# A change to a kernel

A Trainium2 kernel in Tile for eight cores. Each change is traced through the code before it is run; then its result is given, and at the end why.

## The inputs

From the reference program:

~~~python
D_MODEL = 1024
BATCH = 1
SEQ = 1024
DEPTH = 2
CTX_LEN = 256
GRID_W = 64
N_MIXERS = 2
EPS = 1e-6
N_MOD = 6
POOL_WINDOWS = (2, 4, 8, 16)
POOL_GROUPS = 4
POOL_GROUP_DIM = D_MODEL // POOL_GROUPS
MLSTM_HEADS = 8
MLSTM_V_DIM = D_MODEL // MLSTM_HEADS
MLSTM_QK_DIM = MLSTM_V_DIM // 2
MLSTM_QK_WIDTH = MLSTM_HEADS * MLSTM_QK_DIM
MLSTM_V_WIDTH = MLSTM_HEADS * MLSTM_V_DIM
MLSTM_IN_WIDTH = 2 * MLSTM_QK_WIDTH + 2 * MLSTM_V_WIDTH + 4 * MLSTM_HEADS
MLSTM_CHUNK = 64
D_FF = ((8 * D_MODEL // 3 + 255) // 256) * 256
CONV_K = 3
N_POOL_LAYERS = (DEPTH + 1) // 2
N_MLSTM_LAYERS = DEPTH // 2
kernel_name = 'hybrid_pool_mlstm_dit_block'
_drawn_inputs = setup_float32
def setup_float32(seed: int = 0) -> dict:
    key = jax.random.key(0)
    ks = jax.random.split(key, 20)
    nrm = jax.random.normal
    f32 = jnp.float32
    b_gate = jnp.concatenate([0.1 * nrm(ks[10], (N_MLSTM_LAYERS, 2 * MLSTM_HEADS), f32),
                              3.0 + 0.5 * nrm(ks[11], (N_MLSTM_LAYERS, 2 * MLSTM_HEADS), f32)], axis=-1)
    return {
        'x': nrm(ks[0], (BATCH, SEQ, D_MODEL), f32),
        'c': nrm(ks[1], (BATCH, D_MODEL), f32),
        'ctx': nrm(ks[2], (BATCH, CTX_LEN, D_MODEL), f32),
        'c_ctx': nrm(ks[3], (D_MODEL,), f32),
        'mod_w': nrm(ks[4], (DEPTH, D_MODEL, N_MOD * D_MODEL), f32) * D_MODEL ** -0.5,
        'mod_b': 0.02 * nrm(ks[5], (DEPTH, N_MOD * D_MODEL), f32),
        'norm_g': 1.0 + 0.05 * nrm(ks[6], (DEPTH, 4, D_MODEL), f32),
        'pool_w': nrm(ks[7], (N_POOL_LAYERS, POOL_GROUPS, POOL_GROUP_DIM, POOL_GROUP_DIM), f32) * POOL_GROUP_DIM ** -0.5,
        'pool_scale': 1.0 + 0.05 * nrm(ks[8], (N_POOL_LAYERS, D_MODEL), f32),
        'mlstm_w_in': nrm(ks[9], (N_MLSTM_LAYERS, D_MODEL, MLSTM_IN_WIDTH), f32) * D_MODEL ** -0.5,
        'mlstm_b_gate': b_gate,
        'mlstm_conv_w': nrm(ks[12], (N_MLSTM_LAYERS, CONV_K, CONV_K, 1, 2 * MLSTM_QK_WIDTH), f32) / CONV_K,
        'mlstm_conv_b': 0.02 * nrm(ks[13], (N_MLSTM_LAYERS, 2 * MLSTM_QK_WIDTH), f32),
        'mlstm_w_out': nrm(ks[14], (N_MLSTM_LAYERS, MLSTM_V_WIDTH, D_MODEL), f32) * MLSTM_V_WIDTH ** -0.5,
        'ffn_w_in': nrm(ks[15], (DEPTH, D_MODEL, 2 * D_FF), f32) * D_MODEL ** -0.5,
        'ffn_conv_w': nrm(ks[16], (DEPTH, CONV_K, CONV_K, 1, D_FF), f32) / CONV_K,
        'ffn_conv_b': 0.02 * nrm(ks[17], (DEPTH, D_FF), f32),
        'ffn_w_out': nrm(ks[18], (DEPTH, D_FF, D_MODEL), f32) * D_FF ** -0.5,
    }
def setup_float32(seed=0):
    import zlib
    import numpy as np
    out = dict(_drawn_inputs(seed))
    spreads = {}
    factors = {'ctx': 2.817, 'mlstm_conv_b': 5.006, 'ffn_conv_b': 5.22}
    for name, (base, spread) in spreads.items():
        noise = np.random.default_rng([zlib.crc32(name.encode()), seed]).standard_normal(out[name].shape)
        drawn = base * np.exp(spread * noise) if base else spread * noise
        out[name] = jnp.asarray(drawn.astype(out[name].dtype))
    for name, factor in factors.items():
        out[name] = (out[name] * factor).astype(out[name].dtype)
    return out
def setup_inputs():
    return {k: jnp.asarray(v).astype(jnp.bfloat16) for k, v in setup_float32(0).items()}
~~~

## The kernel

This version passes the check below. Parts that the changes do not touch are left out, as marked.

~~~python
import contextlib
import numpy as np
from concourse import mybir
import concourse.bass as bass
from concourse.replica_groups import get_cc_xor_peer_info
bf16 = mybir.dt.bfloat16
f32 = mybir.dt.float32
AF = mybir.ActivationFunctionType
ALU = mybir.AluOpType
GROUPS = [list(range(8))]
EPS = 1e-6
FW = (128, 128, 96)
FOFF = (0, 128, 256)
def input_shard_spec():
    s8 = ("core_a", "core_b", "hbm")
    return {
        "x": (None, s8, None),
        "mod_w": (None, None, s8),
        "mod_b": (None, s8),
        "ffn_conv_w": (None, None, None, None, s8),
        "ffn_conv_b": (None, s8),
    }
def _pool_matrix(n, win):
    pos = np.arange(n)
    lo = np.clip(pos - win // 2, 0, n)
    hi = np.clip(pos - win // 2 + win, 0, n)
    m = np.zeros((n, n), np.float32)
    for t in range(n):
        m[lo[t]:hi[t], t] = np.float32(1.0) / np.float32(hi[t] - lo[t])
        m[t, t] -= 1.0
    return m
# ... lines 32 to 73 left out
def kernel(tc, ins, outs):
    nc = tc.nc
    with contextlib.ExitStack() as st:
        _body(tc, nc, ins, outs, st)
def _body(tc, nc, ins, outs, st):
# ... lines 79 to 82 left out
    ET = mybir.EngineType
    st.enter_context(tc.manual_schedule(engines={ET.PE, ET.Activation}))
    def T(shape, dt, name, tag=None):
        return pool.tile(shape, dt, name=name, tag=tag or name)
    def W(shape, dt, name):
        return (work1 if name in ("th", "zz", "sq", "yg") else work).tile(shape, dt, name=name, tag=name)
    def PS(name="ps"):
        return psum.tile([128, 512], f32, name=name, tag="bank")
    def after(dma, inst):
        tc.add_manual_dep(
            dma.ins, inst.ins.name,
            mybir.DependencyInfo(mybir.DependencyClass.Sync, mybir.DependencyReason.DATA),
            reason="prefetch order")
    def coll(out, in_, stream=None, **kw):
        with tc.collective(replica_groups=GROUPS, shared_outs=[out], sems=1, stream=stream) as cc:
            (sem,) = cc.sems
            n = cc.remote_dma_broadcast_einops(out, in_, remote_sem=sem, **kw)
            cc.wait_inc(sem, n, acquire=[out])
    def coll_pieces(outs_, ins_, stream, **kw):
        with tc.collective(replica_groups=GROUPS, shared_outs=outs_, sems=len(outs_), stream=stream) as cc:
            n = [cc.remote_dma_broadcast_einops(o, i, remote_sem=sem, **kw)
                 for o, i, sem in zip(outs_, ins_, cc.sems)]
            for o, k, sem in zip(outs_, n, cc.sems):
                cc.wait_inc(sem, k, acquire=[o])
    mm = nc.tensor.matmul
    def warm(n):
        p = PS()
        for i in range(n):
            mm(p[:], lhsT=cb[:, 0:128], rhs=cb[:, 128:640], start=True, stop=True)
    act = nc.scalar.activation
    V = nc.vector
# ... lines 114 to 117 left out
    def table(name):
        nc.scalar.preload_act_table_set(name)
    EXPLN, SILU, EXPTANH = "natural_log_exp_and_others", "silu_and_others", "exp_and_others"
# ... lines 121 to 125 left out
    modw = [T([128, 8, 768], bf16, "modw0", "modw"), None]
# ... lines 127 to 129 left out
    xt = T([128, 1024], bf16, "xt")
# ... lines 131 to 146 left out
    poolw = T([128, 4, 2, 256], bf16, "poolw")
# ... lines 148 to 166 left out
    wvog = T([128, 8, 260], bf16, "wvog")
    mcr = T([9, 128], bf16, "mcr")
    mcb = T([1, 128], bf16, "mcb")
# ... lines 170 to 175 left out
    for g in range(4):
        nc.sync.dma_start(out=bgate[:, g:g + 1],
                          in_=ins["mlstm_b_gate"][0:1, bass.ds(pid + 8 * g, 1)].to_broadcast([128, 1]))
    def load_mlstm(gate):
        ds = [nc.sync.dma_start(out=cb[:, 640:2048], in_=cb_d[:, 640:2048]),
              nc.sync.dma_start(out=cf[:], in_=cf_d[:, :]),
              nc.sync.dma_start(out=wqk[:, :, 0:64], in_=mwi[:, :, bass.ds(pid * 64, 64)]),
              nc.sync.dma_start(out=wqk[:, :, 64:128], in_=mwi[:, :, bass.ds(pid * 64 + 512, 64)]),
              nc.sync.dma_start(out=wvog[:, :, 0:128], in_=mwi[:, :, bass.ds(pid * 128 + 1024, 128)]),
              nc.sync.dma_start(out=wvog[:, :, 128:256], in_=mwi[:, :, bass.ds(pid * 128 + 2048, 128)])]
        for g in range(4):
            nc.sync.dma_start(out=wvog[:, :, 256 + g:257 + g], in_=mwi[:, :, bass.ds(pid + (3072 + 8 * g), 1)])
        for d in ds:
            after(d, gate)
# ... lines 190 to 194 left out
    V.memset(one1[:], 1.0)
    half1 = T([1, 512], bf16, "half1")
    V.memset(half1[:], 0.5)
    gpx = [T([128, 18, 66], bf16, "gpx%d" % i) for i in range(3)]
    gpc = [T([128, 258], bf16, "gpc%d" % i) for i in range(3)]
    for i in range(3):
        nc.gpsimd.memset(gpx[i][:], 0.0)
        nc.gpsimd.memset(gpc[i][:], 0.0)
    table(EXPLN)
    p = PS()
# ... lines 205 to 207 left out
    act(ce[:], cT, AF.Exp, scale=-1.0)
    V.tensor_scalar(ce[:], ce[:], 1.0, None, op0=ALU.add)
    V.reciprocal(ce[:], ce[:])
    sT = T([128, 8, 2], bf16, "sT")
# ... lines 212 to 217 left out
    def mod_vectors(l):
        p = PS()
        for i in range(6):
            for k in range(8):
                mm(p[:, 2 * i:2 * i + 2], lhsT=modw[l][:, k, 128 * i:128 * i + 128], rhs=sT[:, k, :],
                   start=(k == 0), stop=(k == 7))
        mv = W([128, 6, 2], f32, "mv")
        V.tensor_tensor(mv[:], p[:, 0:12].rearrange("p (i v) -> p i v", v=2),
                        mbc[:, 6 * l:6 * l + 6].unsqueeze(2).to_broadcast([128, 6, 2]), op=ALU.add)
        coll(mods[l][:].rearrange("p j k v -> p (j k v)").rearrange("p (r f) -> p r f", r=8),
             mv[:].rearrange("p i v -> p (i v)"), stream="mod", repeat="R p f -> S p R f")
    mod_vectors(0)
    ng = T([128, 72], f32, "ng")
# ... lines 231 to 233 left out
    def G(l, j):
        return ng[:, (l * 4 + j) * 8:(l * 4 + j) * 8 + 8]
    pscb = T([128, 8], bf16, "pscb")
    V.tensor_copy(pscb[:], ng[:, 64:72])
    for hh in range(2):
        p = PS()
        for i in range(4):
            mm(p[:, 128 * i:128 * i + 128], lhsT=pscb[:, 4 * hh + i:4 * hh + i + 1].to_broadcast([128, 128]),
               rhs=identb, start=True, stop=True)
        V.tensor_tensor(poolw[:, 2 * hh:2 * hh + 2], poolw[:, 2 * hh:2 * hh + 2],
                        p[:].rearrange("p (g o) -> p g o", g=2).unsqueeze(2).to_broadcast([128, 2, 2, 256]), op=ALU.mult)
    fcw = T([128, 3, 20], f32, "fcw")
    for ft in range(3):
        p = PS()
        mm(p[0:FW[ft], 0:20], lhsT=fcr[:, FOFF[ft]:FOFF[ft] + FW[ft]], rhs=identb[0:20, 0:20], start=True, stop=True)
        V.tensor_copy(fcw[0:FW[ft], ft, :], p[0:FW[ft], 0:20])
    mcol = T([128, 9], f32, "mcol")
    mdiag = T([128, 9, 128], bf16, "mdiag")
    bg = T([128, 4], f32, "bg")
    def mlstm_consts():
        p = PS()
        mm(p[:, 0:9], lhsT=mcr[:], rhs=identb[0:9, 0:9], start=True, stop=True)
        V.tensor_scalar(mcol[:], p[:, 0:9], 0.5, None, op0=ALU.mult)
        for tap in range(9):
            nc.gpsimd.tensor_scalar(mdiag[:, tap, :], identb, mcol[:, tap:tap + 1], None, op0=ALU.mult)
        nc.gpsimd.tensor_copy(bg[:], bgate[:])
    def build_diag(l):
        d = pool.tile([128, 3, 9, 128], bf16, name="fdiag%d" % l, tag="fdiag")
        for ft in range(3):
            for tap in (range(9) if ft == 2 else (3, 4, 5) if l == 0 else ()):
                nc.gpsimd.tensor_scalar(d[0:FW[ft], ft, tap, 0:FW[ft]], identb[0:FW[ft], 0:FW[ft]],
                                fcw[0:FW[ft], ft, 9 * l + tap:9 * l + tap + 1], None, op0=ALU.mult)
        return d
    NT = 160
    XT = T([128, 8, NT], f32, "XT")
    def rms_tok(src, n, name):
        junk = W([128, 8, 160], bf16, "sq")[:].rearrange("p k t -> p (k t)")[:, 0:1024]
        ss = T([128, 1], f32, name + "ss")
        act(junk[0:n], src[:], AF.Square, accum_out=ss[0:n])
        act(ss[0:n], ss[0:n], AF.Ln, scale=1.0 / 1024, bias=epst[0:n])
        act(ss[0:n], ss[0:n], AF.Exp, scale=-0.5)
        return ss
    rx = rms_tok(xt, 128, "rx")
    rc = rms_tok(cw, 96, "rc")
    rM = T([128, 512], bf16, "rM")
    V.tensor_scalar(rM[:], Mx, rx[:], None, op0=ALU.mult)
    rMc = T([96, 4, 32], bf16, "rMc")
    V.tensor_scalar(rMc[:], mc[:, 1:5, :], rc[0:96], None, op0=ALU.mult)
    DTG = ((0, 1, 2), (3, 4, 5), (6, 7))
    def yview(p, n, nt):
        return p[:, 0:n * nt].rearrange("p (k t) -> p k t", t=nt)
    pY = []
    for dts in DTG:
        pX, pP = PS(), PS()
        vx, vp = yview(pX, 3, NT), yview(pP, 3, NT)
        for i, dt in enumerate(dts):
            g = dt // 2
            xs, cs = xt[:, dt * 128:dt * 128 + 128], cw[:, dt * 128:dt * 128 + 128]
            mm(vx[:, i, 0:128], lhsT=xs, rhs=identb, start=True, stop=True)
            mm(vp[:, i, 0:128], lhsT=xs, rhs=rM[:, 128 * g:128 * g + 128], start=True, stop=True)
            mm(vx[:, i, 128:160], lhsT=cs, rhs=mc[:, 0, :], start=True, stop=True)
            mm(vp[:, i, 128:160], lhsT=cs, rhs=rMc[:, g, :], start=True, stop=True)
        n = len(dts)
        V.tensor_copy(XT[:, dts[0]:dts[0] + n, :], vx[:, 0:n, :])
        pY.append(vp)
    gs1_inst = []
    def gvec(name, l, j, gj, one_plus):
        t = T([128, 8, 2], f32, name)
        gb = G(l, gj).unsqueeze(2).to_broadcast([128, 8, 2])
        if one_plus:
            gs1_inst.append(V.scalar_tensor_tensor(t[:], mods[l][:, j], 1.0, gb, op0=ALU.add, op1=ALU.mult))
        else:
            V.tensor_tensor(t[:], mods[l][:, j], gb, op=ALU.mult)
        return t
    gs1 = gvec("gs1_0", 0, 1, 0, True)
    gg1 = gvec("gg1_0", 0, 2, 1, False)
    gs2 = gvec("gs2_0", 0, 4, 2, True)
    gg2 = gvec("gg2_0", 0, 5, 3, False)
    w0 = (nc.sync.dma_start(out=wg[0][:], in_=fwin[0][:, :, bass.ds(pid * 352 + 2816, 352)]),
          nc.sync.dma_start(out=wu[0][:], in_=fwin[0][:, :, bass.ds(pid * 352, 352)]))
# ... lines 314 to 318 left out
    def shift(l, j):
        t = T([128, 8, 2], bf16, "shb%d%d" % (l, j))
        V.tensor_copy(t[:], mods[l][:, j])
        return t
    def ffn_bias(l):
        sh = shift(l, 3)
        p = PS()
        for h, w in enumerate((wg[l], wu[l])):
            for ft in range(3):
                for k in range(8):
# ... lines 329 to 331 left out
        pv = p[:, 0:12].rearrange("p (h f v) -> p h f v", h=2, f=3)
# ... lines 333 to 357 left out
    def rstd_from(pss, nt, dt, name):
        t = W([128, nt], f32, "rsl")
        act(t[:], pss[:, 0:nt], AF.Ln, scale=1.0 / 1024, bias=epst[:])
        r = W([128, nt], dt, name)
        act(r[:], t[:], AF.Exp, scale=-0.5)
        return r
# ... lines 364 to 382 left out
    def norm_gather(gs, nt, name):
# ... lines 384 to 402 left out
        hq = [pool.tile([128, 8, 2, nt], bf16, name="%s_%d" % (name, q), tag="hq%d" % q) for q in range(4)]
# ... lines 404 to 407 left out
    def ffn_mid(l, hq, nt, diag, fb, hooks):
        ctx = nt > 128
        aR = [pool.tile([128, 8, nt], bf16, name="aR%d_%d" % (l, ft), tag="aR%d" % ft) for ft in range(3)]
        aT = [pool.tile([128, 8, nt], bf16, name="aT%d_%d" % (l, ft), tag="aT%d" % ft) for ft in range(3)]
        pend = []
        def project(wsel, fw, fo):
            pp = [PS() for _ in range(3 if ctx else 2)]
            first = None
            for k in range(8):
                for hh in range(2):
                    inst = mm(pp[hh][0:fw, :].rearrange("p (r t) -> p r t", t=128), lhsT=wsel[:, k, fo:fo + fw],
                              rhs=hq[k // 2][:, 4 * hh:4 * hh + 4, k % 2, 0:128], start=(k == 0), stop=(k == 7))
                    first = first or inst
                if ctx:
                    mm(pp[2][0:fw, 0:256].rearrange("p (r t) -> p r t", t=32),
                       lhsT=wsel[:, k, fo:fo + fw], rhs=hq[k // 2][:, :, k % 2, 128:160], start=(k == 0), stop=(k == 7))
            return pp, first
        def send(ft):
            coll(aR[ft][0:FW[ft]], aT[ft][0:FW[ft]], stream="main", rearrange="R p S f -> S p R f")
            hooks.get((ft, 1), lambda i: None)(None)
        for ft in range(3):
# ... lines 429 to 467 left out
            if ft < 2:
                def finish(ft=ft, fw=fw, acc=acc, us=us, bias=bias):
                    for hh in range(2):
                        sl = W([128, 512], bf16, "sl")
                        act(sl[0:fw].rearrange("p (r t) -> p r t", t=64), acc[0:fw, 8 * hh:8 * hh + 8, :], AF.Silu,
                            bias=bias)
                        V.tensor_tensor(aT[ft][0:fw, 4 * hh:4 * hh + 4, 0:128],
                                        sl[0:fw].rearrange("p (r t) -> p r t", t=128),
                                        us[0:fw, 4 * hh:4 * hh + 4, 0:128], op=ALU.mult)
                    send(ft)
# ... lines 478 to 494 left out
    def load_wout(l, gate):
        w = pool.tile([128, 8, 3, 1024], bf16, name="wout%d" % l, tag="wout")
        src = ins["ffn_w_out"][l].rearrange("(r f) o -> f r o", f=352)
        for ft in range(3):
            for q in range(4):
                d = nc.sync.dma_start(out=w[0:FW[ft], 2 * q:2 * q + 2, ft, :],
                                      in_=src[FOFF[ft]:FOFF[ft] + FW[ft], 2 * q:2 * q + 2, :])
                if gate is not None:
                    after(d, gate)
        wout[l] = w
    def down_T(aR, l, nt):
        banks = [PS() for _ in DTG]
        views = [yview(b, 3, nt) for b in banks]
        for ft in range(3):
            fw = FW[ft]
            for dt in range(8):
                o = views[dt // 3][:, dt % 3, :]
                for R in range(8):
                    mm(o, lhsT=wout[l][0:fw, R, ft, dt * 128:dt * 128 + 128], rhs=aR[ft][0:fw, R, :],
                       start=(ft == 0 and R == 0 and dt % 3 == 0), stop=(ft == 2 and R == 7 and dt in (2, 5, 7)))
        return views
    residual(yps, gg1, NT)
    hq = norm_gather(gs2, NT, "hq0")
    fb = ffn_bias(0)
    modw[1] = T([128, 8, 768], bf16, "modw1", "modw")
    table(SILU)
    def pre0(inst):
        for i in range(2):
            d = nc.sync.dma_start(out=modw[1][:, 4 * i:4 * i + 4, :], in_=mw_d[1][:, 4 * i:4 * i + 4, :])
            after(d, inst)
        load_wout(0, inst)
        load_mlstm(inst)
    def pre1(inst):
        mod_vectors(1)
    aR = ffn_mid(0, hq, NT, fdiag, fb, {(0, 0): pre0, (0, 2): pre1})
    table(EXPLN)
    yv = down_T(aR, 0, NT)
    residual(yv, gg2, NT)
    gs1 = gvec("gs1_1", 1, 1, 0, True)
    gg1 = gvec("gg1_1", 1, 2, 1, False)
    gs2 = gvec("gs2_1", 1, 4, 2, True)
    sh = shift(1, 0)
    vb = T([128, 2, 260], f32, "vb")
    for vec in range(2):
        p = PS()
        for k in range(8):
            mm(p[:, 0:260], lhsT=sh[:, k, vec:vec + 1].to_broadcast([128, 128]), rhs=wvog[:, k, :],
               start=(k == 0), stop=(k == 7))
        V.tensor_copy(vb[:, vec, :], p[:, 0:260])
        V.tensor_tensor(vb[:, vec, 256:260], vb[:, vec, 256:260], bg[:], op=ALU.add)
    qb = T([128, 2], f32, "qb")
    p = PS()
    for k in range(8):
        mm(p[:, 0:2], lhsT=wqk[:, k, :], rhs=sh[:, k, :], start=(k == 0), stop=(k == 7))
    V.tensor_copy(qb[:], p[:, 0:2])
    hq = norm_gather(gs1, NT, "hq1")
    fdiag = build_diag(1)
    mwo = T([128, 8, 1024], bf16, "mwo", "modw")
    wu[1] = T([128, 8, 352], bf16, "wu1", "wu")
    wg[1] = T([128, 8, 352], bf16, "wg1", "wg")
    def load_late(gate):
        ds = [nc.sync.dma_start(out=wg[1][:], in_=fwin[1][:, :, bass.ds(pid * 352 + 2816, 352)]),
              nc.sync.dma_start(out=wu[1][:], in_=fwin[1][:, :, bass.ds(pid * 352, 352)])]
        ds += [nc.sync.dma_start(out=mwo[:, 4 * i:4 * i + 4, :],
                                 in_=ins["mlstm_w_out"][0].rearrange("(k p) o -> p k o", p=128)[:, 4 * i:4 * i + 4, :])
               for i in range(2)]
        for d in ds:
            after(d, gate)
        load_wout(1, gate)
    Gr = T([128, 2, 2, 32], f32, "Gr")
    nc.gpsimd.memset(Gr[:], 0.0)
    LF = T([128, 192], f32, "LF")
    nc.gpsimd.memset(LF[:], 0.0)
    v1 = T([128, 10, 129], bf16, "v1", "cw")
    nc.gpsimd.memset(v1[:, :, 128:129], 1.0)
    cmx = T([42, 128], f32, "cmx")
    nc.gpsimd.memset(cmx[:], 0.0)
    ends = T([42, 2], f32, "ends")
    nc.gpsimd.memset(ends[:], 0.0)
    nrl = T([42, 1], f32, "nrl")
    nc.gpsimd.memset(nrl[:], 0.0)
    mrow = T([1, 64], f32, "mrow")
    nc.gpsimd.memset(mrow[:], 0.0)
    so = T([128, 8, 128], f32, "so", "aR0")
    hctx = T([128, 8, 8, 32], bf16, "hctx", "aR1")
    warm(9)
    pgt = PS()
    pqk = [PS(), PS(), PS()]
    for q in range(4):
        V.tensor_copy(hctx[:, 2 * q:2 * q + 2], hq[q][:, :, :, 128:160].rearrange("p r k t -> p k r t"))
        for i in (2, 3, 4, 5, 6, 7, 8, 9, 0, 1):
            for k in (2 * q, 2 * q + 1):
                if i < 2:
                    lh = hctx[:, k, 4 * i:4 * i + 4, :].rearrange("p r t -> p (r t)")
                else:
                    lh = hq[q][:, i - 2, k % 2, 0:128]
                ginst = mm(pgt[:, 4 * i:4 * i + 4], lhsT=lh, rhs=wvog[:, k, 256:260],
                   start=(k == 0 and i == 2), stop=(k == 7 and i == 1))
        for k in (2 * q, 2 * q + 1):
            for hh in range(2):
                mm(pqk[hh][:].rearrange("p (r t) -> p r t", t=128), lhsT=wqk[:, k, :],
                   rhs=hq[q][:, 4 * hh:4 * hh + 4, k % 2, 0:128], start=(k == 0), stop=(k == 7))
            mm(pqk[2][:, 0:256].rearrange("p (r t) -> p r t", t=32), lhsT=wqk[:, k, :],
               rhs=hq[q][:, :, k % 2, 128:160], start=(k == 0), stop=(k == 7))
    load_late(ginst)
    gp = pgt[:, 0:40].rearrange("p (i w d) -> p w d i", w=2, d=2)
    def gb(vec, d, n):
        return vb[:, vec, 256:260].rearrange("p (w d) -> p w d", w=2)[:, :, d:d + 1].to_broadcast([128, 2, n])
    V.tensor_tensor(Gr[:, :, 0, 0:2], gp[:, :, 0, 0:2], gb(1, 0, 2), op=ALU.add)
    V.tensor_tensor(Gr[:, :, 0, 2:10], gp[:, :, 0, 2:10], gb(0, 0, 8), op=ALU.add)
    V.tensor_tensor(Gr[:, :, 1, 0:2], gp[:, :, 1, 1::-1], gb(1, 1, 2), op=ALU.add)
    V.tensor_tensor(Gr[:, :, 1, 2:10], gp[:, :, 1, 9:1:-1], gb(0, 1, 8), op=ALU.add)
    lfr = Gr[:, 1, :, 0:10]
    lsa = T([128, 2, 10], f32, "lsa")
    V.scalar_tensor_tensor(lsa[:], lfr, -1.0, lfr, op0=ALU.mult, op1=ALU.max)
    act(lsa[:], lsa[:], AF.Exp, scale=-1.0)
    act(lsa[:], lsa[:], AF.Ln, bias=1.0)
    table(EXPTANH)
    V.scalar_tensor_tensor(LF[:].rearrange("p (d x) -> p d x", x=96)[:, :, 0:10], lfr, 0.0, lsa[:],
                           op0=ALU.min, op1=ALU.subtract)
    mgx, mgc = gpx[0], gpc[0]
    act(mgc[:, 1:257], pqk[2][:, 0:256], AF.Identity, bias=qb[:, 1:2])
    for hh in range(2):
        act(mgx[:, 1 + 8 * hh:9 + 8 * hh, 1:65], pqk[hh][:].rearrange("p (r t) -> p r t", t=64), AF.Identity,
            bias=qb[:, 0:1])
    def vo_pair(i):
        p = PS()
        n = 128 if i < 2 else 256
        pv = p[:].rearrange("p (c f) -> p c f", c=2)
        for c in range(2):
            for k in range(8):
                if i < 2:
                    lh = hctx[:, k, 4 * c:4 * c + 4, :].rearrange("p r t -> p (r t)")
                else:
                    lh = hq[k // 2][:, i + c - 2, k % 2, 0:128]
                mm(pv[:, c, 0:n], lhsT=lh, rhs=wvog[:, k, 0:n], start=(k == 0), stop=(k == 7))
        vec = 1 if i < 2 else 0
        V.tensor_tensor(v1[:, i:i + 2, 0:128], pv[:, :, 0:128], vb[:, vec:vec + 1, 0:128].to_broadcast([128, 2, 128]),
                        op=ALU.add)
        if i >= 2:
            V.tensor_tensor(so[:, i - 2:i, :], pv[:, :, 128:256], vb[:, 0:1, 128:256].to_broadcast([128, 2, 128]),
                            op=ALU.add)
    qk = T([128, 1280], bf16, "qk", "aT2")
    def conv_qk(out, n, taps, src):
        p = PS()
        for j, tap in enumerate(taps):
            o, s = src(p, tap)
            mm(o, lhsT=mdiag[:, tap, :], rhs=s, start=(j == 0), stop=False)
        mm(p[:, 0:n], lhsT=mcb[:], rhs=half1[:, 0:n], start=False, stop=True)
        th = W([128, 512], f32, "th")
        act(th[:, 0:n], p[:, 0:n], AF.Tanh)
        V.scalar_tensor_tensor(out, th[:, 0:n], 1.0, p[:, 0:n], op0=ALU.add, op1=ALU.mult)
    def conv_x(hh):
        conv_qk(qk[:, 256 + 512 * hh:768 + 512 * hh], 512, range(9), lambda p, tap: (
            p[:].rearrange("p (r t) -> p r t", t=64),
            mgx[:, 8 * hh + tap // 3:8 * hh + tap // 3 + 8, tap % 3:tap % 3 + 64]))
    vo_pair(2)
    pA = PS()
    mm(pA[0:42, 0:128], lhsT=Gr[:, 0].rearrange("p d i -> p (d i)")[:, 0:42], rhs=identf, start=True, stop=False)
    for w in range(2):
        for d in range(2):
            mm(pA[0:42, 128 * w:128 * w + 128], lhsT=LF[:, 64 * d:64 * d + 42], rhs=tri[d],
               start=(w == 1 and d == 0), stop=(d == 1))
    F, B = slice(0, 10), slice(32, 42)
    u = T([42, 128], f32, "u")
    V.tensor_copy(u[:], pA[0:42, 0:128])
    V.tensor_tensor_scan(out=cmx[F, :], data0=u[F, :], data1=u[F, :], initial=-3e38, op0=ALU.max, op1=ALU.max)
    V.tensor_tensor_scan(out=cmx[B, ::-1], data0=u[B, ::-1], data1=u[B, ::-1], initial=-3e38, op0=ALU.max, op1=ALU.max)
    for sl, col in ((F, 127), (B, 0)):
        V.tensor_copy(ends[sl, 0:1], pA[sl, 128 + col:129 + col])
        V.tensor_copy(ends[sl, 1:2], cmx[sl, col:col + 1])
    conv_qk(qk[:, 0:256], 256, (3, 4, 5), lambda p, tap: (p[:, 0:256], mgc[:, tap - 3:tap + 253]))
    conv_x(0)
    pB = PS()
    for w in range(2):
        mm(pB[0:1, 64 * w:64 * w + 42], lhsT=ends[:, w:w + 1], rhs=identf[0:42, 0:42], start=True, stop=True)
    crow = T([1, 42], f32, "crow")
    V.tensor_copy(crow[:], pB[0:1, 64:106])
    for d in range(2):
        V.tensor_tensor_scan(out=mrow[:, 32 * d + 1:32 * d + 11], data0=crow[:, 32 * d:32 * d + 10],
                             data1=pB[0:1, 32 * d:32 * d + 10], initial=0.0, op0=ALU.max, op1=ALU.subtract)
    conv_x(1)
    pC = PS()
    mm(pC[0:42, 0:1], lhsT=mrow[:, 0:42], rhs=one1[:, 0:1], start=True, stop=True)
    mp = T([42, 1], f32, "mp")
    V.tensor_copy(mp[:], pC[0:42, 0:1])
    nr = T([42, 128], f32, "nr")
    V.tensor_scalar(nr[:], cmx[:], mp[:], -1.0, op0=ALU.max, op1=ALU.mult)
    V.tensor_copy(nrl[F], nr[F, 127:128])
    V.tensor_copy(nrl[B], nr[B, 0:1])
    emt = T([42, 128], f32, "emt")
    V.tensor_tensor(emt[:], nr[:], pA[0:42, 128:256], op=ALU.add)
    acol = T([42, 1], f32, "acol")
    act(acol[:], nrl[:], AF.Exp, bias=mp[:])
    wend = T([42, 128], f32, "wend")
    act(wend[:], u[:], AF.Exp, bias=nrl[:])
    at = T([42, 128], bf16, "at")
    act(at[:], nr[:], AF.Exp, bias=mp[:])
    act(emt[:], emt[:], AF.Exp)
    aq = T([42, 10], f32, "aq")
    V.tensor_scalar(aq[:], Qsel[0:42, :], acol[:], None, op0=ALU.mult)
    vo_pair(0)
    vo_pair(4)
    pD = PS()
    for w, t in enumerate((u, wend, emt)):
        mm(pD[:, 64 * w:64 * w + 42], lhsT=t[:], rhs=identf[0:42, 0:42], start=True, stop=True)
    mm(pD[:, 192:202], lhsT=edir[0:42, :], rhs=aq[:], start=True, stop=True)
    tcol = T([128, 202], f32, "tcol")
    V.tensor_copy(tcol[:, 0:42], pD[:, 0:42])
    V.tensor_copy(tcol[:, 64:106], pD[:, 64:106])
    V.tensor_copy(tcol[:, 128:170], pD[:, 128:170])
    V.tensor_copy(tcol[:, 192:202], pD[:, 192:202])
    ast = tcol[:, 192:202]
    kq = T([128, 1024], bf16, "kq")
    for hh in range(2):
        p = PS()
        mm(p[:], lhsT=swap, rhs=qk[:, 256 + 512 * hh:768 + 512 * hh], start=True, stop=True)
        nc.scalar.copy(kq[:, 512 * hh:512 * hh + 512], p[:])
    kw = T([128, 2, 10, 64], bf16, "kw")
    for lo, hi in ((2, 10), (0, 2)):
        p = PS()
        for i in range(lo, hi):
            mm(p[:, 64 * (i - lo):64 * (i - lo) + 64], lhsT=qk[64:128, 128 * i:128 * i + 128], rhs=swap[64:128, 0:64],
               start=True, stop=True)
        n = hi - lo
        for d in range(2):
            if d == 0:
                wv = tcol[:, 64 + lo:64 + hi]
            else:
                top = 64 + 32 + (9 if lo else 1)
                wv = tcol[:, top:top - n:-1]
            V.tensor_tensor(kw[:, d, lo:hi, :], p[:, 0:64 * n].rearrange("p (i k) -> p i k", k=64),
                            wv.unsqueeze(2).to_broadcast([128, n, 64]), op=ALU.mult)
    def row(d, c):
        return 2 + c if d == 0 else 41 - c
    dw = T([128, 2, 8, 128], bf16, "dw", "aR2")
    sw = T([128, 2, 8, 128], bf16, "sw", "aT0")
    def dweights(hh, d):
        p = PS()
        mm(p[:].rearrange("p (c t) -> p c t", c=4), lhsT=identb, rhs=masks[d].unsqueeze(1).to_broadcast([128, 4, 128]),
           start=True, stop=False)
        for c4 in range(4):
            rw = row(d, 4 * hh + c4)
            mm(p[:, 128 * c4:128 * c4 + 128], lhsT=identf[0:42, rw:rw + 1].to_broadcast([42, 128]), rhs=nr[:],
               start=False, stop=(c4 == 3))
        for c4 in range(4):
            c = 4 * hh + c4
            act(dw[:, d, c, :], p[:, 128 * c4:128 * c4 + 128], AF.Exp, bias=tcol[:, row(d, c):row(d, c) + 1])
    def scores(hh):
        p = PS()
        for c4 in range(4):
            c = 4 * hh + c4
            mm(p[:, 128 * c4:128 * c4 + 128], lhsT=kq[0:64, 128 * c:128 * c + 128],
               rhs=qk[0:64, 256 + 128 * c:384 + 128 * c], start=True, stop=True)
        for d in range(2):
            V.tensor_tensor(sw[:, d, 4 * hh:4 * hh + 4, :], dw[:, d, 4 * hh:4 * hh + 4, :],
                            p[:].rearrange("p (c t) -> p c t", t=128), op=ALU.mult)
    seqb = [1, 0, 9, 8, 7, 6, 5, 4, 3, 2]
    qs = T([128, 1024], bf16, "qs")
    def qscaled(hh):
        p = PS()
        for c in range(4):
            mm(p[:, 128 * c:128 * c + 128], lhsT=E2[0:42, 128 * (4 * hh + c):128 * (4 * hh + c) + 128], rhs=at[:],
               start=True, stop=True)
        sl = slice(512 * hh, 512 * hh + 512)
        V.tensor_tensor(qs[0:64, sl], p[0:64, :], qk[0:64, 256 + 512 * hh:768 + 512 * hh], op=ALU.mult)
        V.tensor_tensor(qs[64:128, sl], p[64:128, :], kq[64:128, sl], op=ALU.mult)
    qscaled(0)
    dweights(0, 0)
    vo_pair(6)
    qscaled(1)
    dweights(0, 1)
    vo_pair(8)
    Cb = T([128, 8, 129], bf16, "Cb")
    pst = [PS() for _ in range(3)]
    for j in range(9):
        o = pst[j // 3][:, 129 * (j % 3):129 * (j % 3) + 129]
        mm(o[0:64], lhsT=kw[:, 0, j, :], rhs=v1[:, j, :], start=True, stop=True)
        lastg = mm(o[64:128], lhsT=kw[:, 1, seqb[j], :], rhs=v1[:, seqb[j], :], start=True, stop=True)
    cold = None
    for j in range(9):
        o = pst[j // 3][:, 129 * (j % 3):129 * (j % 3) + 129]
        cnew = W([128, 129], f32, "cst")
        if j == 0:
            V.tensor_copy(cnew[:], o)
        else:
            V.scalar_tensor_tensor(cnew[:], cold[:], ast[:, j:j + 1], o, op0=ALU.mult, op1=ALU.add)
            nc.gpsimd.tensor_copy(Cb[:, j - 1, :], cnew[:])
        cold = cnew
    scores(0)
    dweights(1, 0)
    dweights(1, 1)
    scores(1)
    for hh in range(2):
        act(so[:, 4 * hh:4 * hh + 4, :], so[:, 4 * hh:4 * hh + 4, :], AF.Tanh, scale=0.5)
    hsT = T([128, 8, 128], bf16, "hsT", "h")
    outg = []
    for cs in ((0, 1, 2), (3, 4, 5), (6, 7)):
        pd2 = [PS(), PS()]
        for i, c in enumerate(cs):
            for d in range(2):
                o = pd2[d][:, 129 * i:129 * i + 129]
                mm(o, lhsT=sw[:, d, c, :], rhs=v1[:, 2 + c, :], start=True, stop=False)
                jj = c if d == 0 else 7 - c
                sl = slice(64 * d, 64 * d + 64)
                mm(o, lhsT=qs[sl, 128 * c:128 * c + 128], rhs=Cb[sl, jj, :], start=False, stop=True)
        outg.append(pd2)
    hst = []
    def flush(n, c0, hs):
        p2 = PS()
        for i in range(n):
            mm(p2[:, 128 * i:128 * i + 128], lhsT=hs[:, i, :], rhs=identb, start=True, stop=True)
        nc.scalar.mul(hsT[:, c0:c0 + n, :], p2[:, 0:128 * n].rearrange("p (c t) -> p c t", t=128), 0.5)
    for cs, pd2 in zip(((0, 1, 2), (3, 4, 5), (6, 7)), outg):
        n, c0 = len(cs), cs[0]
        den = W([128, 2, 3], f32, "den")
        for d in range(2):
            dd = pd2[d][:, 128:128 + 129 * (n - 1) + 1:129]
            ev = tcol[:, 128 + row(0, c0):128 + row(0, c0) + n] if d == 0 else \
                tcol[:, 128 + row(1, c0):128 + row(1, c0) - n:-1]
            V.tensor_tensor(den[:, d, 0:n], dd, ev, op=ALU.max)
# ... lines 816 to 818 left out
        for i in range(n):
            nc.scalar.mul(t0[:, i, :], pd2[0][:, 129 * i:129 * i + 128], den[:, 0, i:i + 1])
            V.scalar_tensor_tensor(t0[:, i, :], pd2[1][:, 129 * i:129 * i + 128], den[:, 1, i:i + 1], t0[:, i, :],
                                   op0=ALU.mult, op1=ALU.add)
        hs = W([128, 3, 128], bf16, "hs")
        V.scalar_tensor_tensor(hs[:, 0:n, :], so[:, c0:c0 + n, :], 1.0, t0[:, 0:n, :], op0=ALU.add, op1=ALU.mult)
        hst.append((n, c0, hs))
        if len(hst) > 1:
            flush(*hst[-2])
    flush(*hst[-1])
    hsR = T([128, 8, 128], bf16, "hsR", "xt")
    coll(hsR[:], hsT[:], stream="main", rearrange="R p S f -> S p R f")
    table(EXPLN)
    NX = 128
    warm(4)
    yv = []
    for dts in DTG:
        p = PS()
        v = yview(p, 3, NX)
        for i, dt in enumerate(dts):
            for R in range(8):
                mm(v[:, i, :], lhsT=mwo[:, R, dt * 128:dt * 128 + 128], rhs=hsR[:, R, :], start=(R == 0), stop=(R == 7))
        yv.append(v)
    residual(yv, gg1, NX)
    hq = norm_gather(gs2, NX, "hq2")
    fb = ffn_bias(1)
    warm(6)
    table(SILU)
    xtok = T([128, 1024], f32, "xtok", "kw")
    for hh in range(2):
        p = PS()
        for i in range(4):
            nc.tensor.transpose(p[:, 128 * i:128 * i + 128], XT[:, 4 * hh + i, 0:128], identf)
        V.tensor_copy(xtok[:, 512 * hh:512 * hh + 512], p[:])
    gg2 = gvec("gg2_1", 1, 5, 3, False)
    ggb = T([128, 1024], f32, "ggb", "kq")
    for hh in range(2):
        p = PS()
        for i in range(4):
            mm(p[:, 128 * i:128 * i + 128], lhsT=gg2[:, 4 * hh + i, 0:1].to_broadcast([128, 128]), rhs=identf,
               start=True, stop=True)
        V.tensor_copy(ggb[:, 512 * hh:512 * hh + 512], p[:])
    aR = ffn_mid(1, hq, NX, fdiag, fb, {})
    table(EXPLN)
    pd = [PS(), PS()]
    for ft in range(3):
        fw = FW[ft]
        for hh in range(2):
            for R in range(8):
                mm(pd[hh][:], lhsT=aR[ft][0:fw, R, :], rhs=wout[1][0:fw, R, ft, 512 * hh:512 * hh + 512],
                   start=(ft == 0 and R == 0), stop=(ft == 2 and R == 7))
    ssf = T([128, 2], f32, "ssf")
    ygf = T([128, 1024], f32, "ygf", "poolw")
    for hh in range(2):
        junk = W([128, 8, 160], bf16, "sq")[:].rearrange("p k t -> p (k t)")[:, 0:1024]
        act(junk[:, 0:512], pd[hh][:], AF.Square, accum_out=ssf[:, hh:hh + 1])
        V.tensor_tensor(ygf[:, 512 * hh:512 * hh + 512], pd[hh][:], ggb[:, 512 * hh:512 * hh + 512], op=ALU.mult)
    V.tensor_tensor(ssf[:, 0:1], ssf[:, 0:1], ssf[:, 1:2], op=ALU.add)
    act(ssf[:, 0:1], ssf[:, 0:1], AF.Ln, scale=1.0 / 1024, bias=epst[:])
    act(ssf[:, 0:1], ssf[:, 0:1], AF.Exp, scale=-0.5)
    fin = T([128, 1024], bf16, "fin", "Cb")
    oq = [T([128, 8, 256], bf16, "oq%d" % q, "hq%d" % q) for q in range(4)]
    for q in range(4):
        nc.gpsimd.memset(oq[q][:], 0.0)
    for q in range(4):
        sl = slice(256 * q, 256 * q + 256)
        V.scalar_tensor_tensor(fin[:, sl], ygf[:, sl], ssf[:, 0:1], xtok[:, sl], op0=ALU.mult, op1=ALU.add)
    with tc.collective(replica_groups=GROUPS, shared_outs=[t[:] for t in oq], sems=4, stream="main") as cc:
        for arm in tc.SwitchCoreId([ET.Pool], n=256):
            rank = arm.logical % 8
            if rank:
                peer = get_cc_xor_peer_info(arm.logical, rank, node_id_4=arm.node_id_4)
                for q in range(4):
                    cc.remote_dma(oq[q][:, rank, :], fin[:, 256 * q:256 * q + 256], remote_sem=cc.sems[q],
                                  pid=peer.peer_pid, routing_id=peer.peer_routing_id,
                                  dma_engine_mask=peer.peer_dma_mask)
            else:
                cc.wait_entry_barrier(synchronizes=[])
                inc = sum(bin(get_cc_xor_peer_info(arm.logical + r, r, node_id_4=arm.node_id_4).peer_dma_mask).count("1")
                          for r in range(1, 8))
                for q in range(4):
                    cc.wait_inc(cc.sems[q], inc, acquire=[oq[q][:]])
    ov = outs[0][0].rearrange("(r p) d -> p r d", p=128)
    nc.scalar.dma_start(out=ov[:, 0, :], in_=fin[:])
    for q in range(4):
        nc.sync.dma_start(out=ov[:, 1:8, 256 * q:256 * q + 256], in_=oq[q][:, 1:8, :])
~~~

## The check

Each version is built for the chip and then run in the instruction-level simulator with its race detector on. The run must end, and the outputs must be finite and agree with the reference within bounds. A version can fail by a data race, a semaphore race, a deadlock, NaN or inf, wrong values, a read of memory that it has not written, or a refusal by the build. The simulator fills memory that was never written with NaN and refuses most reads of bytes that still belong to an earlier tile. Tile gives a tile its slot at its first write; tiles of one tag take their slots in the order in which the code first writes them, while other ready work may be reordered; a deadlock over slots is found when the kernel is built. The race detector takes semaphore waits and drains, with what follows from them, as order. Queue order serves between TensorE's matmuls and transposes, except in the row-tile case below; on another engine it does not order a compute instruction's write after an earlier compute instruction's read, whatever the distance. It also counts as data races, when nothing orders them, two engines on one PSUM bank and 32-partition quadrant, reads included; two matmuls from different row tiles of one tiling mode into one bank and quadrant; and two Pool instructions in which different Q7 cores both read or both write the same 16 partitions, the cores being counted from each operand's start partition. A wait on an engine's compute instruction covers its earlier compute instructions. Most reads of SBUF or PSUM bytes last written under another tensor's name are refused, padding included.

## Change 1, to the kernel above

~~~diff
--- before.py
+++ after.py
@@ -247,13 +247,15 @@
         p = PS()
         mm(p[0:FW[ft], 0:20], lhsT=fcr[:, FOFF[ft]:FOFF[ft] + FW[ft]], rhs=identb[0:20, 0:20], start=True, stop=True)
         V.tensor_copy(fcw[0:FW[ft], ft, :], p[0:FW[ft], 0:20])
-    mcol = T([128, 9], f32, "mcol")
+    mcol = T([128, 10], f32, "mcol")
     mdiag = T([128, 9, 128], bf16, "mdiag")
     bg = T([128, 4], f32, "bg")
     def mlstm_consts():
         p = PS()
         mm(p[:, 0:9], lhsT=mcr[:], rhs=identb[0:9, 0:9], start=True, stop=True)
-        V.tensor_scalar(mcol[:], p[:, 0:9], 0.5, None, op0=ALU.mult)
+        mm(p[:, 16:17], lhsT=mcb[:], rhs=half1[:, 0:1], start=True, stop=True)
+        V.tensor_scalar(mcol[:, 0:9], p[:, 0:9], 0.5, None, op0=ALU.mult)
+        V.tensor_copy(mcol[:, 9:10], p[:, 16:17])
         for tap in range(9):
             nc.gpsimd.tensor_scalar(mdiag[:, tap, :], identb, mcol[:, tap:tap + 1], None, op0=ALU.mult)
         nc.gpsimd.tensor_copy(bg[:], bgate[:])
@@ -563,6 +565,9 @@
         load_wout(1, gate)
     Gr = T([128, 2, 2, 32], f32, "Gr")
     nc.gpsimd.memset(Gr[:], 0.0)
+    qs = T([128, 2, 1024], bf16, "qs")
+    nc.gpsimd.memset(qs[64:128, 0, :], 0.0)
+    nc.gpsimd.memset(qs[0:64, 1, :], 0.0)
     LF = T([128, 192], f32, "LF")
     nc.gpsimd.memset(LF[:], 0.0)
     v1 = T([128, 10, 129], bf16, "v1", "cw")
@@ -617,23 +622,23 @@
     for hh in range(2):
         act(mgx[:, 1 + 8 * hh:9 + 8 * hh, 1:65], pqk[hh][:].rearrange("p (r t) -> p r t", t=64), AF.Identity,
             bias=qb[:, 0:1])
-    def vo_pair(i):
-        p = PS()
-        n = 128 if i < 2 else 256
-        pv = p[:].rearrange("p (c f) -> p c f", c=2)
-        for c in range(2):
+    def token_proj(tiles, col, dest, bias):
+        p = PS()
+        n = len(tiles)
+        pv = p[:, 0:128 * n].rearrange("p (c f) -> p c f", c=n)
+        for c, i in enumerate(tiles):
             for k in range(8):
                 if i < 2:
-                    lh = hctx[:, k, 4 * c:4 * c + 4, :].rearrange("p r t -> p (r t)")
+                    lh = hctx[:, k, 4 * i:4 * i + 4, :].rearrange("p r t -> p (r t)")
                 else:
-                    lh = hq[k // 2][:, i + c - 2, k % 2, 0:128]
-                mm(pv[:, c, 0:n], lhsT=lh, rhs=wvog[:, k, 0:n], start=(k == 0), stop=(k == 7))
-        vec = 1 if i < 2 else 0
-        V.tensor_tensor(v1[:, i:i + 2, 0:128], pv[:, :, 0:128], vb[:, vec:vec + 1, 0:128].to_broadcast([128, 2, 128]),
-                        op=ALU.add)
-        if i >= 2:
-            V.tensor_tensor(so[:, i - 2:i, :], pv[:, :, 128:256], vb[:, 0:1, 128:256].to_broadcast([128, 2, 128]),
-                            op=ALU.add)
+                    lh = hq[k // 2][:, i - 2, k % 2, 0:128]
+                mm(pv[:, c, :], lhsT=lh, rhs=wvog[:, k, col:col + 128], start=(k == 0), stop=(k == 7))
+        V.tensor_tensor(dest, pv, bias.to_broadcast([128, n, 128]), op=ALU.add)
+    def v_proj(tiles):
+        vec = 1 if tiles[0] < 2 else 0
+        token_proj(tiles, 0, v1[:, tiles[0]:tiles[-1] + 1, 0:128], vb[:, vec:vec + 1, 0:128])
+    def o_proj(tiles):
+        token_proj(tiles, 128, so[:, tiles[0] - 2:tiles[-1] - 1, :], vb[:, 0:1, 128:256])
     qk = T([128, 1280], bf16, "qk", "aT2")
     def conv_qk(out, n, taps, src):
         p = PS()
@@ -644,11 +649,25 @@
         th = W([128, 512], f32, "th")
         act(th[:, 0:n], p[:, 0:n], AF.Tanh)
         V.scalar_tensor_tensor(out, th[:, 0:n], 1.0, p[:, 0:n], op0=ALU.add, op1=ALU.mult)
+    def conv_x1():
+        acc = T([128, 512], f32, "acc1", "xt")
+        av = acc[:].rearrange("p (r t) -> p r t", t=64)
+        for tap in range(9):
+            src = mgx[:, 8 + tap // 3:16 + tap // 3, tap % 3:tap % 3 + 64]
+            if tap == 0:
+                V.tensor_scalar(av, src, mcol[:, 0:1], mcol[:, 9:10], op0=ALU.mult, op1=ALU.add)
+            else:
+                V.scalar_tensor_tensor(av, src, mcol[:, tap:tap + 1], av, op0=ALU.mult, op1=ALU.add)
+        return acc
+    def silu_x1(acc):
+        th = W([128, 512], f32, "th")
+        act(th[:], acc[:], AF.Tanh)
+        V.scalar_tensor_tensor(qk[:, 768:1280], th[:], 1.0, acc[:], op0=ALU.add, op1=ALU.mult)
     def conv_x(hh):
         conv_qk(qk[:, 256 + 512 * hh:768 + 512 * hh], 512, range(9), lambda p, tap: (
             p[:].rearrange("p (r t) -> p r t", t=64),
             mgx[:, 8 * hh + tap // 3:8 * hh + tap // 3 + 8, tap % 3:tap % 3 + 64]))
-    vo_pair(2)
+    v_proj((2, 3, 4, 5))
     pA = PS()
     mm(pA[0:42, 0:128], lhsT=Gr[:, 0].rearrange("p d i -> p (d i)")[:, 0:42], rhs=identf, start=True, stop=False)
     for w in range(2):
@@ -663,6 +682,7 @@
     for sl, col in ((F, 127), (B, 0)):
         V.tensor_copy(ends[sl, 0:1], pA[sl, 128 + col:129 + col])
         V.tensor_copy(ends[sl, 1:2], cmx[sl, col:col + 1])
+    acc1 = conv_x1()
     conv_qk(qk[:, 0:256], 256, (3, 4, 5), lambda p, tap: (p[:, 0:256], mgc[:, tap - 3:tap + 253]))
     conv_x(0)
     pB = PS()
@@ -673,7 +693,7 @@
     for d in range(2):
         V.tensor_tensor_scan(out=mrow[:, 32 * d + 1:32 * d + 11], data0=crow[:, 32 * d:32 * d + 10],
                              data1=pB[0:1, 32 * d:32 * d + 10], initial=0.0, op0=ALU.max, op1=ALU.subtract)
-    conv_x(1)
+    v_proj((6, 7, 8, 9))
     pC = PS()
     mm(pC[0:42, 0:1], lhsT=mrow[:, 0:42], rhs=one1[:, 0:1], start=True, stop=True)
     mp = T([42, 1], f32, "mp")
@@ -693,8 +713,8 @@
     act(emt[:], emt[:], AF.Exp)
     aq = T([42, 10], f32, "aq")
     V.tensor_scalar(aq[:], Qsel[0:42, :], acol[:], None, op0=ALU.mult)
-    vo_pair(0)
-    vo_pair(4)
+    silu_x1(acc1)
+    v_proj((0, 1))
     pD = PS()
     for w, t in enumerate((u, wend, emt)):
         mm(pD[:, 64 * w:64 * w + 42], lhsT=t[:], rhs=identf[0:42, 0:42], start=True, stop=True)
@@ -750,38 +770,36 @@
             V.tensor_tensor(sw[:, d, 4 * hh:4 * hh + 4, :], dw[:, d, 4 * hh:4 * hh + 4, :],
                             p[:].rearrange("p (c t) -> p c t", t=128), op=ALU.mult)
     seqb = [1, 0, 9, 8, 7, 6, 5, 4, 3, 2]
-    qs = T([128, 1024], bf16, "qs")
     def qscaled(hh):
         p = PS()
         for c in range(4):
             mm(p[:, 128 * c:128 * c + 128], lhsT=E2[0:42, 128 * (4 * hh + c):128 * (4 * hh + c) + 128], rhs=at[:],
                start=True, stop=True)
         sl = slice(512 * hh, 512 * hh + 512)
-        V.tensor_tensor(qs[0:64, sl], p[0:64, :], qk[0:64, 256 + 512 * hh:768 + 512 * hh], op=ALU.mult)
-        V.tensor_tensor(qs[64:128, sl], p[64:128, :], kq[64:128, sl], op=ALU.mult)
-    qscaled(0)
-    dweights(0, 0)
-    vo_pair(6)
-    qscaled(1)
-    dweights(0, 1)
-    vo_pair(8)
+        V.tensor_tensor(qs[0:64, 0, sl], p[0:64, :], qk[0:64, 256 + 512 * hh:768 + 512 * hh], op=ALU.mult)
+        V.tensor_tensor(qs[64:128, 1, sl], p[64:128, :], kq[64:128, sl], op=ALU.mult)
     Cb = T([128, 8, 129], bf16, "Cb")
     pst = [PS() for _ in range(3)]
     for j in range(9):
         o = pst[j // 3][:, 129 * (j % 3):129 * (j % 3) + 129]
         mm(o[0:64], lhsT=kw[:, 0, j, :], rhs=v1[:, j, :], start=True, stop=True)
         lastg = mm(o[64:128], lhsT=kw[:, 1, seqb[j], :], rhs=v1[:, seqb[j], :], start=True, stop=True)
-    cold = None
-    for j in range(9):
-        o = pst[j // 3][:, 129 * (j % 3):129 * (j % 3) + 129]
-        cnew = W([128, 129], f32, "cst")
-        if j == 0:
-            V.tensor_copy(cnew[:], o)
-        else:
-            V.scalar_tensor_tensor(cnew[:], cold[:], ast[:, j:j + 1], o, op0=ALU.mult, op1=ALU.add)
-            nc.gpsimd.tensor_copy(Cb[:, j - 1, :], cnew[:])
-        cold = cnew
+    qscaled(0)
+    qscaled(1)
+    Call = T([128, 8, 129], f32, "Call", "poolw")
+    V.tensor_copy(Call[:, 0, :], pst[0][:, 0:129])
+    for j in range(1, 9):
+        V.scalar_tensor_tensor(Call[:, j % 8, :], Call[:, j - 1, :], ast[:, j:j + 1],
+                               pst[j // 3][:, 129 * (j % 3):129 * (j % 3) + 129], op0=ALU.mult, op1=ALU.add)
+        if j == 4:
+            nc.gpsimd.tensor_copy(Cb[:, 0:3, :], Call[:, 1:4, :])
+    dweights(0, 0)
+    o_proj((2, 3, 4, 5))
+    dweights(0, 1)
+    nc.scalar.copy(Cb[:, 3:7, :], Call[:, 4:8, :])
+    nc.scalar.copy(Cb[:, 7, :], Call[:, 0, :])
     scores(0)
+    o_proj((6, 7, 8, 9))
     dweights(1, 0)
     dweights(1, 1)
     scores(1)
@@ -796,8 +814,7 @@
                 o = pd2[d][:, 129 * i:129 * i + 129]
                 mm(o, lhsT=sw[:, d, c, :], rhs=v1[:, 2 + c, :], start=True, stop=False)
                 jj = c if d == 0 else 7 - c
-                sl = slice(64 * d, 64 * d + 64)
-                mm(o, lhsT=qs[sl, 128 * c:128 * c + 128], rhs=Cb[sl, jj, :], start=False, stop=True)
+                mm(o, lhsT=qs[:, d, 128 * c:128 * c + 128], rhs=Cb[:, jj, :], start=False, stop=True)
         outg.append(pd2)
     hst = []
     def flush(n, c0, hs):
@@ -858,6 +875,9 @@
             mm(p[:, 128 * i:128 * i + 128], lhsT=gg2[:, 4 * hh + i, 0:1].to_broadcast([128, 128]), rhs=identf,
                start=True, stop=True)
         V.tensor_copy(ggb[:, 512 * hh:512 * hh + 512], p[:])
+    oqt = T([128, 4, 8, 256], bf16, "oq", "modw")
+    nc.gpsimd.memset(oqt[:], 0.0)
+    oq = [oqt[:, q] for q in range(4)]
     aR = ffn_mid(1, hq, NX, fdiag, fb, {})
     table(EXPLN)
     pd = [PS(), PS()]
@@ -877,13 +897,10 @@
     act(ssf[:, 0:1], ssf[:, 0:1], AF.Ln, scale=1.0 / 1024, bias=epst[:])
     act(ssf[:, 0:1], ssf[:, 0:1], AF.Exp, scale=-0.5)
     fin = T([128, 1024], bf16, "fin", "Cb")
-    oq = [T([128, 8, 256], bf16, "oq%d" % q, "hq%d" % q) for q in range(4)]
-    for q in range(4):
-        nc.gpsimd.memset(oq[q][:], 0.0)
     for q in range(4):
         sl = slice(256 * q, 256 * q + 256)
         V.scalar_tensor_tensor(fin[:, sl], ygf[:, sl], ssf[:, 0:1], xtok[:, sl], op0=ALU.mult, op1=ALU.add)
-    with tc.collective(replica_groups=GROUPS, shared_outs=[t[:] for t in oq], sems=4, stream="main") as cc:
+    with tc.collective(replica_groups=GROUPS, shared_outs=oq, sems=4, stream="main") as cc:
         for arm in tc.SwitchCoreId([ET.Pool], n=256):
             rank = arm.logical % 8
             if rank:
@@ -897,7 +914,7 @@
                 inc = sum(bin(get_cc_xor_peer_info(arm.logical + r, r, node_id_4=arm.node_id_4).peer_dma_mask).count("1")
                           for r in range(1, 8))
                 for q in range(4):
-                    cc.wait_inc(cc.sems[q], inc, acquire=[oq[q][:]])
+                    cc.wait_inc(cc.sems[q], inc, acquire=[oq[q]])
     ov = outs[0][0].rearrange("(r p) d -> p r d", p=128)
     nc.scalar.dma_start(out=ov[:, 0, :], in_=fin[:])
     for q in range(4):
~~~

### Trace

1. Hunks in order.
 - (a) `mcol` grows to 10 columns; `mlstm_consts` gains a matmul into `p[:, 16:17]` and a copy to `mcol[:, 9:10]`.
 - (b) `qs` becomes `[128, 2, 1024]` and gets two Pool memsets, on partitions 64-127 and 0-63.
 - (c) `vo_pair` becomes `token_proj`, `v_proj` and `o_proj`, up to four tiles per bank.
 - (d) `conv_x1` and `silu_x1` are new; `acc1` takes tag "xt".
 - (e) Calls move: `v_proj` early, `o_proj` late, `conv_x(1)` gone.
 - (f) The state chain moves from the "cst" tiles to `Call`, tag "poolw"; `Cb` is filled by Pool and ScalarE.
 - (g) The output matmul uses all 128 rows of `qs[:, d]` and `Cb`.
 - (h) `oq` becomes one tile `oqt`, tag "modw", cleared earlier.

2. (a) `mm(p[:, 16:17], lhsT=mcb[:], rhs=half1[:, 0:1], ...)` has K=1, M=128, N=1. The neighbouring matmul has K=9, so both start at row 0 and lie in the first row strip. Does its `start=True` harm columns 0:9? The Trainium skill's page on PSUM says that such a matmul clears bits over the bank, not data, and nothing accumulates into columns 0:9 afterwards. `half1` is written by `V.memset(half1[:], 0.5)`. The load of `mcb` is in left-out lines; `conv_qk` reads it too. Column 9 holds half the conv bias, which matches the halved taps. No fault here.

3. (d) `conv_x1` at tap 0 reads `mgx[:, 8:16, 0:64]`, at tap 4 `mgx[:, 9:17, 1:65]`, at tap 8 `mgx[:, 10:18, 2:66]`. These equal the old windows for hh=1. Tap 0 computes src*w/2 + b/2; later taps add in f32, so no low-precision accumulation occurs. `silu_x1` gives (tanh(a)+1)*a with a equal to half the conv, as `conv_qk` did. `acc` is 512*4 = 2048 bytes, exactly the size of `xt` and `hsR`. The write order is xt, acc1, hsR; the printed readers of xt end with the pooling matmuls. `silu_x1` precedes the `swap` matmuls that read `qk[:, 768:1280]`. Values and slot agree.

4. (c) `v_proj((2,3,4,5))` has n=4, 512 f32 columns, exactly one bank. Each c closes its eight-k group before the next opens, so a later start cannot spoil an earlier sum. Tile 2 reads `hq[k//2][:, 0, ...]`, tile 9 reads index 7. For (0,1), `hctx[:, k, 4*i:4*i+4, :]` gives 0:4 and 4:8, as c did. `dest` is `v1[:, 2:6]`, `v1[:, 6:10]`, `v1[:, 0:2]`, so all ten tiles are filled before the `kw`/`v1` matmuls. `o_proj` fills `so[:, 0:4]` and `so[:, 4:8]` from columns 128:256 before the Tanh over `so`. The `hq` name is rebound only after the last `o_proj`. Indexing holds.

5. (f) `Call` is 8*129*4 = 4128 bytes against 4096 for `poolw` and `ygf`; the slot takes the maximum. Slot order among the printed holders is poolw, Call, ygf. At j=1 the step reads `Call[:, 0]` and writes `Call[:, 1]`; at j=4 it writes slot 4 and Pool copies 1:4 into `Cb[:, 0:3]`; at j=8 it reads slot 7 and writes slot 0. ScalarE copies slots 4..7 to `Cb[:, 3:7]` and slot 0 to `Cb[:, 7]`, so Cb[j-1] is state j throughout. Is the overwrite of slot 0 at j=8 ordered after its read at j=1? Each step reads the preceding step's result, so the chain of data waits orders it. One PSUM input per VectorE instruction is legal.

6. Could banks deadlock? The PE order is three `pst` banks, two `qscaled`, then `dweights` and `o_proj`. VectorE frees the `pst` and `qscaled` banks using `ast`, `qk`, `kq`, all produced earlier; ScalarE's `Cb` copies need only `Call`. None of those releases depends on a later PE instruction. The pool's depth is left out, but no cycle appears.

7. (g) `qs[:, 0]` carries data in rows 0:64 and zeros above; `qs[:, 1]` the reverse. The zero rows multiply finite `Cb` rows. For d=0, jj=c uses the lower half; for d=1, jj=7-c the upper. The sums equal the old ones, and with K=128 no row tiles differ.

8. (b) The memsets:
 `nc.gpsimd.memset(Gr[:], 0.0)`
 `nc.gpsimd.memset(qs[64:128, 0, :], 0.0)`
 `nc.gpsimd.memset(qs[0:64, 1, :], 0.0)`
 `nc.gpsimd.memset(LF[:], 0.0)`
 Which Q7 cores write which partitions? The check counts cores from the operand's start partition. `Gr[:]` starts at 0: cores 4-7 write 64-127. `qs[64:128, 0, :]` starts at 64: core 0 writes 64-79, core 1 80-95, core 2 96-111, core 3 112-127. `LF[:]` again puts cores 4-7 on 64-127. So core 0 for `qs` and core 4 for `Gr` or `LF` both write partitions 64-79.

9. Does something order them? These are different tiles with no common bytes, so no data dependency exists. Neither `qs` nor `LF` replaces an earlier tile by a printed tag, so no slot wait falls between them. Pool queue order does not help: the Trainium skill's GPSIMD page says that consecutive Pool instructions are no barrier between Q7 cores, and a core begins the next instruction once its own share is done. Every other printed Pool compute instruction starts at partition 0 (`mdiag`, `d[0:FW[ft]]`, `v1`, `cmx`, `hctx`'s neighbours being VectorE), so the core-to-partition map was uniform before. The doubt left is whether the builder adds a wait for this, or whether the detector asks for common bytes; its wording names partitions and counts read against read as well, which points to partitions alone.

10. The second memset, `qs[0:64, 1, :]`, starts at 0 and keeps cores 0-3 on partitions 0-63. It agrees with its neighbours.

11. (h) `oqt` is 4*8*256*2 = 16384 bytes, equal to `mwo`. The order under "modw" is modw0, modw1, mwo, oqt, and the `mwo` matmuls precede it in code. `oq[q][:, rank, :]` indexes `[128, 8, 256]` correctly. The memset precedes the collective that names these slices as shared outs. Space grows by about 2 KiB for `qs`, less the removed "cst"; the total cannot be formed. The bodies of `_constants`, `ffn_bias`, `ffn_mid`, `norm_gather` and `residual` are partly left out and are not guessed at.

12. Weighing: arithmetic, indices, slots and banks agree everywhere traced. The one open fault is step 8, a Pool memset starting at partition 64 beside full-height Pool memsets with no wait between. The forecast is a data race reported between `qs[64:128, 0, :]` and a neighbour such as `Gr[:]` or `LF[:]`; a pass remains possible if a wait unseen here separates them.

Verdict before the run: it fails with a data race (chance of passing: 36 in 100).

### Result

The version passed the check.

## Why change 1 passed

A near version was refused by the build:

~~~text
ValueError: Not enough space for pool "wk1" with 9 kb per partition, max_allocated=0 in MemoryType.SB. There was 8.15625 kb per partition left
Pool allocated at kernel.py:92
~~~

From that version to this one:

~~~diff
--- before.py
+++ after.py
@@ -651,5 +651,5 @@
         V.scalar_tensor_tensor(out, th[:, 0:n], 1.0, p[:, 0:n], op0=ALU.add, op1=ALU.mult)
     def conv_x1():
-        acc = W([128, 512], f32, "zz")
+        acc = T([128, 512], f32, "acc1", "xt")
         av = acc[:].rearrange("p (r t) -> p r t", t=64)
         for tap in range(9):
~~~

`acc = T([128, 512], f32, "acc1", "xt")` is where it could most easily have broken. The accumulator must survive from `conv_x1()` to `silu_x1(acc1)`, so it needs 512 × 4 = 2048 bytes per partition. `xt` ([128, 1024] bf16) and `hsR` ([128, 8, 128] bf16) are also 2048 bytes, so tag "xt" does not grow. The printed readers of `xt` (`rms_tok` and the pooling matmuls) come before `acc1`, and `silu_x1` comes before `hsR`, so the three holders follow one another.

The near version wrote `W([128, 512], f32, "zz")`, and `W` sends "zz" to `work1`. The build refused pool "wk1": 9 kb asked, 8.15625 kb left, 864 bytes short. That "wk1" is `work1` is likely; its opening lines are not printed. The line shown is the only one that differs: with "zz" at 2048 bytes the pools do not fit, and with the tag "xt", which adds nothing, they do. The rule, that a tag's slot takes its largest tile, is the builder's.

The `qs` memsets start at partitions 64 and 0 beside full-height ones, and `Gr`, `qs` and `LF` are separate live tiles with no common byte. The check's wording asks for no common byte, so likely a wait that is not printed orders the pair; the run does not show it.

On a chip. No chip run of this version is shown, and a pass in the simulator leaves that open.

The trace in hindsight. The forecast of step 12 went wrong. Step 8 counted cores correctly: `qs[64:128, 0, :]` puts core 0 on partitions 64-79, while `Gr[:]` and `LF[:]` put core 4 there. Step 9 then leaned to the view that shared partitions suffice, "its wording names partitions", which agrees with the check's text, and had itself noted that the builder might add a wait; step 12 forecast the race all the same. That an added wait clears the pair is likely, but not shown by the run.

Step 3 named the right slot, compared its 2048 bytes with the other holders and checked order and values, but did not say what this means for space. Step 11 left the space total unformed, which is fair since the pool sizes are not printed, yet it never noted that reusing "xt" is what spares room in another pool. The other counts hold.

To carry over. When a new long-lived scratch tile borrows a tag, compare its bytes with the tag's other tiles and check that the earlier holder's readers and its own readers fall in order; and before forecasting a race between two Pool instructions on common partitions, ask also whether different Q7 cores both read or both write them and whether a wait may order them, and leave the forecast open where the printed code does not settle it.
